# A change to a kernel

A Trainium2 kernel in Tile. Each change is traced through the code before it is run; then its result is given, and at the end why.

## The inputs

From the reference program:

~~~python
D_MODEL = 1024
BATCH = 1
SEQ = 1024
DEPTH = 1
N_MIXERS = 3
EPS = 1e-6
ATTN_GROUPS = ((128, 1), (512, 4), (2048, 16))
ATTN_N_GROUPS = len(ATTN_GROUPS)
ATTN_HEADS_PER_GROUP = 8
ATTN_HEAD_DIM = 64
ATTN_BLOCK = 128
ATTN_GROUP_WIDTH = ATTN_HEADS_PER_GROUP * ATTN_HEAD_DIM
ATTN_IN_WIDTH = ATTN_N_GROUPS * 3 * ATTN_GROUP_WIDTH
CONV_CHANNELS = D_MODEL
CONV_WIDTH = 31
HGRN_EXPAND = 128
HGRN_HEADS = D_MODEL // HGRN_EXPAND
HGRN_KEY_DIM = HGRN_HEADS * HGRN_EXPAND
HGRN_HEAD_V = D_MODEL // HGRN_HEADS
HGRN_VALUE_DIM = HGRN_HEADS * HGRN_HEAD_V
HGRN_CHUNK = 64
FFN_HIDDEN = 2816
FFN_CONV_WIDTH = 3
N_ATTN_LAYERS = len(range(0, DEPTH, N_MIXERS))
N_CONV_LAYERS = len(range(1, DEPTH, N_MIXERS))
N_HGRN_LAYERS = len(range(2, DEPTH, N_MIXERS))
kernel_name = "hybrid_dilated_attn_conformer_hgrn2_trunk"
_drawn_inputs = setup_inputs
def setup_inputs(seed: int = 0) -> dict:
    key = jax.random.key(seed)
    ks = iter(jax.random.split(key, 32))
    D = D_MODEL
    F2 = 2 * FFN_HIDDEN
    def nrm(shape, scale):
        return scale * jax.random.normal(next(ks), shape, jnp.float32)
    def gain(shape):
        return 1.0 + nrm(shape, 0.02)
    return {
        "x": nrm((BATCH, SEQ, D), 1.0),
        "mixer_norm": gain((DEPTH, D)),
        "ffn_norm": gain((DEPTH, D)),
        "attn_w_in": nrm((N_ATTN_LAYERS, D, ATTN_IN_WIDTH), D ** -0.5),
        "attn_q_gain": gain((N_ATTN_LAYERS, ATTN_N_GROUPS, ATTN_HEAD_DIM)),
        "attn_k_gain": gain((N_ATTN_LAYERS, ATTN_N_GROUPS, ATTN_HEAD_DIM)),
        "attn_w_out": nrm((N_ATTN_LAYERS, ATTN_GROUP_WIDTH, D), ATTN_GROUP_WIDTH ** -0.5),
        "conv_w_in": nrm((N_CONV_LAYERS, D, 2 * CONV_CHANNELS), D ** -0.5),
        "conv_b_in": nrm((N_CONV_LAYERS, 2 * CONV_CHANNELS), 0.02),
        "conv_dw_w": nrm((N_CONV_LAYERS, CONV_WIDTH, CONV_CHANNELS), CONV_WIDTH ** -0.5),
        "conv_dw_b": nrm((N_CONV_LAYERS, CONV_CHANNELS), 0.02),
        "conv_ln_g": gain((N_CONV_LAYERS, CONV_CHANNELS)),
        "conv_ln_b": nrm((N_CONV_LAYERS, CONV_CHANNELS), 0.02),
        "conv_w_out": nrm((N_CONV_LAYERS, CONV_CHANNELS, D), CONV_CHANNELS ** -0.5),
        "conv_b_out": nrm((N_CONV_LAYERS, D), 0.02),
        "hgrn_w_in": nrm((N_HGRN_LAYERS, D, 2 * HGRN_KEY_DIM + 2 * HGRN_VALUE_DIM), D ** -0.5),
        "hgrn_lb_logits": nrm((DEPTH, HGRN_KEY_DIM), 1.0),
        "hgrn_norm_g": gain((N_HGRN_LAYERS, HGRN_VALUE_DIM)),
        "hgrn_w_out": nrm((N_HGRN_LAYERS, HGRN_VALUE_DIM, D), HGRN_VALUE_DIM ** -0.5),
        "ffn_w_up": nrm((DEPTH, D, F2), D ** -0.5),
        "ffn_conv_w": nrm((DEPTH, FFN_CONV_WIDTH, F2), FFN_CONV_WIDTH ** -0.5),
        "ffn_conv_b": nrm((DEPTH, F2), 0.02),
        "ffn_w_down": nrm((DEPTH, FFN_HIDDEN, D), FFN_HIDDEN ** -0.5),
    }
def setup_inputs(seed=0):
    import zlib
    import numpy as np
    out = dict(_drawn_inputs(seed))
    spreads = {}
    factors = {'mixer_norm': 8.0,
     'ffn_norm': 3.78,
     'attn_q_gain': 8.0,
     'attn_k_gain': 8.0,
     'ffn_conv_b': 3.773}
    for name, (base, spread) in spreads.items():
        noise = np.random.default_rng([zlib.crc32(name.encode()), seed]).standard_normal(out[name].shape)
        drawn = base * np.exp(spread * noise) if base else spread * noise
        out[name] = __import__('jax').numpy.asarray(drawn.astype(out[name].dtype))
    for name, factor in factors.items():
        out[name] = (out[name] * factor).astype(out[name].dtype)
    return out
~~~

## The kernel

This version passes the check below. Parts that the changes do not touch are left out, as marked.

~~~python
from contextlib import ExitStack
import concourse.bass as bass
import concourse.tile as tile
from concourse import mybir
from concourse.masks import make_identity
from concourse._compat import with_exitstack
F32 = mybir.dt.float32
F32R = mybir.dt.float32r
I32 = mybir.dt.int32
AF = mybir.ActivationFunctionType
ALU = mybir.AluOpType
AX = mybir.AxisListType
PSUM = bass.MemoryType.PSUM
DRAM = bass.MemoryType.DRAM
P = 128
S = 1024
D = 1024
KT = D // P
NH = 8
DH = 64
GW = NH * DH
F = 2816
NF = F // P
EPS = 1e-6
NEG = -1e30
WA = 11
WB = 10
LA = 2
T = dict(v=2.6, vs=0.85, w=3.1, norm=-0.2, val=0.6, kept=3.2, scale=2.5, hT=4.2, hs=4.45, sc=6.45,
# ... lines 30 to 33 left out
def trunk(ctx: ExitStack, tc: tile.TileContext, x, mixer_norm, ffn_norm, w_in, q_gain, k_gain,
          w_out, w_up, conv_w, conv_b, w_down, out):
    nc = tc.nc
    const = ctx.enter_context(tc.tile_pool(name="const", bufs=1))
    ident = const.tile([P, P], F32, name="ident")
    make_identity(nc, ident)
    gbc = const.tile([P, D], F32, name="gbc")
    half = const.tile([P, 8], F32, name="half")
    nc.gpsimd.memset(half, -0.5)
    mask = const.tile([P, 2, 2, P], F32, name="mask")
    qpos = const.tile([P, 2], F32, name="qpos")
    mask2 = const.tile([P, P], F32, name="mask2")
    cw = const.tile([P, 4, 2 * NF], F32, name="cw")
# ... lines 47 to 52 left out
    gains = const.tile([P, 6], F32, name="gains")
    dram = ctx.enter_context(tc.tile_pool(name="dram", bufs=1, space=DRAM))
    ud = {(g, hf): dram.tile([S, 264], F32, name=f"ud{g}{hf}") for g in range(3) for hf in range(2)}
    od = dram.tile([S, GW], F32, name="od")
    small = ctx.enter_context(tc.tile_pool(name="small", bufs=4))
    def rstd(ss, n, count):
        t = small.tile([P, 8], F32, name="ms")
        r = small.tile([P, 8], F32, name="rs")
        nc.gpsimd.tensor_scalar(t[:, :n], ss, 1.0 / count, EPS, op0=ALU.mult, op1=ALU.add)
        nc.gpsimd.tensor_tensor(r[:, :n], t[:, :n], half[:, :n], op=ALU.pow)
        return r[:, :n]
    pw = tc.tile_pool(name="pw", bufs=1, side="left", reuse_waits="tile")
    AW = pw.__enter__()
    hh = AW.tile([P, KT + 1, S], F32R, name="hh")
    hl = AW.tile([P, KT + 1, S], F32R, name="hl")
    pa = tc.tile_pool(name="pa", bufs=1, side="right", reuse_waits="tile")
    A = pa.__enter__()
    pq = tc.tile_pool(name="pq", bufs=1, space=PSUM, side="left", reuse_waits="tile")
    PQ = pq.__enter__()
    ppa = tc.tile_pool(name="ppa", bufs=1, space=PSUM, side="right", reuse_waits="tile")
    PA = ppa.__enter__()
    class Normed:
        def __init__(self, i, xt):
            self.i, self.xt = i, xt
            self.n = A.tile([P, D], F32, name="xn", tag="sm", bufs=2)
            ss = small.tile([P, 1], F32, name="ss1")
            nc.scalar.activation(self.n, xt, AF.Square, accum_out=ss)
            self.r = rstd(ss, 1, D)
        def scale(self):
            nc.vector.scalar_tensor_tensor(self.n, self.xt, self.r, gbc, op0=ALU.mult, op1=ALU.mult)
        def turn(self, q):
            pt = PA.tile([P, 4, P], F32, name="xT", tag="s", bufs=2)
            for j in range(4):
                kt = 4 * q + j
                nc.tensor.transpose(pt[:, j], self.n[:, kt * P:(kt + 1) * P], ident)
            dst = (slice(None), slice(4 * q, 4 * q + 4), slice(self.i * P, (self.i + 1) * P))
            nc.scalar.copy(hh[dst], pt)
            nc.vector.tensor_sub(hl[dst], pt, hh[dst].bitcast(F32))
    slot0 = {2: 0, 1: 8, 0: 7}
    def toks(g, t, k, c):
        return t[:, (k + slot0[g]) % (KT + 1), c * P:(c + 1) * P]
    def reorder(g, k):
        for t, copy in ((hh, nc.scalar.copy if k % 2 else nc.vector.tensor_copy), (hl, nc.gpsimd.tensor_copy)):
# ... lines 96 to 101 left out
            else:
                src = src.rearrange("p (r b e c n) -> p b c e r n", r=4, b=2, e=2, c=4)
                dst = dst.rearrange("p (b c e r n) -> p b c e r n", r=4, b=2, e=2, c=4)
                for b in range(2):
                    for e in range(2):
                        copy(dst[:, b, :, e], src[:, b, :, e])
    def rows(g, t, c):
        t = t.rearrange("(n r) c -> r n c", r=8)
        if g == 0:
            return t[:, c * 16:(c + 1) * 16]
        if g == 1:
            r, b = divmod(c, 2)
            return t[r::4, b * 64:(b + 1) * 64]
        return t[c]
    units = [(2, 0), (2, 1), (1, 0), (1, 1), (0, 0), (0, 1)]
    last = {4: 0, 5: 1}
    Ws = {}
    def load_x(i):
        xt = A.tile([P, D], F32, name="xt", tag="wraw", bufs=4)
        nc.sync.dma_start(xt, rows(2, x, i))
        return xt
    raws = {}
    def load_raw(u, kt):
        g, hf = units[u]
        if u == 0 and kt in (3, 4):
            raw = A.tile([P, D], F32, name="raw0", tag="wraw", bufs=4)[:, :768]
            raw = raw.rearrange("p (t c) -> p t c", t=3)
        else:
            raw = AW.tile([P, 3, 256], F32, name="raw", bufs=3)
        src = w_in[kt * P:(kt + 1) * P, g * 3 * GW:(g + 1) * 3 * GW]
        nc.sync.dma_start(raw, src.rearrange("p (t c) -> p t c", t=3)[:, :, hf * 256:(hf + 1) * 256])
        raws[u, kt] = raw
    def load_w(u, kt):
        w = AW.tile([P, 2, 768], F32R, name="w", bufs=WA)
        rv = raws[u, kt].rearrange("p t c -> p (t c)")
        nc.scalar.copy(w[:, 0], rv)
        (nc.vector if kt in (0, 2, 4, 5, 7) else nc.gpsimd).tensor_sub(w[:, 1], rv, w[:, 0].bitcast(F32))
        Ws[u, kt] = w
    class Block:
        def __init__(self, u, n):
            self.u = u
            self.g, self.hf = units[u]
            self.c = n
            self.has_prev = n > 0 if self.g == 0 else self.g == 1 and n % 2 == 1
            self.prev = None
            self.pT, self.pt = {}, {}
        def project(self, k):
            if k == 0:
                self.qk = PQ.tile([P, 512], F32, name="qk", bufs=2)
            a, b = toks(self.g, hh, k, self.c), toks(self.g, hl, k, self.c)
            w = Ws[self.u, k]
            nc.tensor.matmul(self.qk, a, w[:, 0, :512], start=k == 0, stop=False)
            nc.tensor.matmul(self.qk, a, w[:, 1, :512], start=False, stop=False)
            nc.tensor.matmul(self.qk, b, w[:, 0, :512], start=False, stop=k == KT - 1)
        def project_v(self, k):
            if k == 0:
                self.vp = PA.tile([P, 256], F32, name="vp", bufs=1)
            a, b = toks(self.g, hh, k, self.c), toks(self.g, hl, k, self.c)
            w = Ws[self.u, k]
            nc.tensor.matmul(self.vp, a, w[:, 0, 512:], start=k == 0, stop=False)
            nc.tensor.matmul(self.vp, a, w[:, 1, 512:], start=False, stop=False)
            nc.tensor.matmul(self.vp, b, w[:, 0, 512:], start=False, stop=k == KT - 1)
        def norm(self):
            self.qn = A.tile([P, 8, DH], F32, name="qn", bufs=2)
            nc.scalar.activation(self.qn.rearrange("p h d -> p (h d)"), self.qk, AF.Square)
            ss = small.tile([P, 8], F32, name="ss8")
            nc.vector.tensor_reduce(ss, self.qn, axis=AX.X, op=ALU.add)
            self.r = rstd(ss, 8, DH)
        def scale(self):
            nc.vector.tensor_tensor(self.qn, self.qk.rearrange("p (h d) -> p h d", d=DH),
                                    self.r[:, :, None].to_broadcast([P, 8, DH]), op=ALU.mult)
        def values(self):
            self.v = v = A.tile([P, 4, 2, DH], F32R, name="v", bufs=4)
            vv = self.vp.rearrange("p (h d) -> p h d", h=4)
            nc.scalar.copy(v[:, :, 0], vv)
            nc.vector.tensor_sub(v[:, :, 1], vv, v[:, :, 0].bitcast(F32))
        def own(self, z, e):
            hd = slice(e * DH, (e + 1) * DH)
            if self.has_prev:
                return self.kT[hd, z, :, P:]
            return self.kT[hd, z].rearrange("p a (e k) -> p a e k", e=2)[:, :, e]
        def kept(self):
            self.kT = kT = A.tile([P, 2, 2, 2 * P], F32R, name="kT", bufs=2)
# ... lines 185 to 195 left out
        def heads_T(self):
            self.tr = PA.tile([P, 4, P], F32, name="tr", tag="tr", bufs=2)
            for j in range(4):
                nc.tensor.transpose(self.tr[:, j], self.qn[:, 2 * j:2 * j + 2], ident)
        def heads_split(self):
            g, tr = self.g, self.tr
            self.qT = qT = A.tile([P, 2, 2, P], F32R, name="qT", bufs=2)
# ... lines 203 to 216 left out
        def scores(self):
            self.lo = lo = 0 if self.has_prev else P
            self.nk = 2 if self.has_prev else 1
            sc = [PA.tile([P, 2, 2 * P], F32, name=f"s{e}", tag="s", bufs=2) for e in range(2)]
# ... lines 221 to 235 left out
        def softmax(self):
            g, hf, c, lo, src = self.g, self.hf, self.c, self.lo, self.src
            if self.u not in last:
                st = A.tile([P, 264], F32, name="ust", bufs=2)
            else:
                self.mt = A.tile([P, 3, 264], F32, name="mt", bufs=2)
# ... lines 242 to 245 left out
            self.sm = sm = A.tile([P, 4, 2 * P], F32, name="sm", tag="sm", bufs=2)
# ... lines 247 to 253 left out
        def weights_T(self, p):
            lo, nk = self.lo, self.nk
            self.pt[p] = pt = PA.tile([P, 2, nk, P], F32, name="pt", tag="tr", bufs=2)
            for e in range(2):
                for j in range(nk):
                    nc.tensor.transpose(pt[:, e, j], self.sm[:, 2 * p + e, lo + j * P:lo + (j + 1) * P],
                                        ident)
        def weights_split(self, p):
            nk, pt = self.nk, self.pt[p]
            self.pT[p] = pT = A.tile([P, 2, 2, nk, P], F32R, name="pT", tag="pt", bufs=2)
            nc.scalar.copy(pT[:, 0], pt)
            nc.vector.tensor_sub(pT[:, 1], pt, pT[:, 0].bitcast(F32))
        def attend(self, p):
            nk, pT = self.nk, self.pT[p]
            vs = (self.prev.v, self.v) if self.has_prev else (self.v,)
            if p == 0:
                self.uo = PA.tile([P, 4, 2, DH], F32, name="u", bufs=1)
# ... lines 271 to 278 left out
        def finish(self):
            g, hf, c, st, uo = self.g, self.hf, self.c, self.st, self.uo
            nc.vector.tensor_reduce(st[:, 0:256].rearrange("p (h d) -> p h d", h=4),
                                    uo.rearrange("p h z d -> p h d z"), axis=AX.X, op=ALU.add)
            if self.u in last:
                self.merge()
            else:
                nc.sync.dma_start(rows(g, ud[g, hf], c), st)
        def merge_weights(self):
            if self.u not in last:
                return
            mt = self.mt
            nm = small.tile([P, 4], F32, name="nm")
            neg, sums = mt[:, :, 256:260], mt[:, :, 260:264]
            nc.vector.tensor_reduce(nm, neg.rearrange("p g h -> p h g"), axis=AX.X, op=ALU.min)
            e = small.tile([P, 3, 4], F32, name="e")
            nc.vector.tensor_tensor(e, nm[:, None, :].to_broadcast([P, 3, 4]), neg, op=ALU.subtract)
            nc.scalar.activation(e, e, AF.Exp)
            z3 = small.tile([P, 3, 4], F32, name="z3")
            nc.gpsimd.tensor_tensor(z3, e, sums, op=ALU.mult)
            z = small.tile([P, 4], F32, name="z")
            nc.gpsimd.tensor_add(z, z3[:, 0], z3[:, 1])
            nc.gpsimd.tensor_add(z, z, z3[:, 2])
            self.e, self.z = e, z
        def merge_others(self):
            if self.u not in last:
                return
            mt = self.mt
            rz = small.tile([P, 4], F32, name="rz")
            nc.vector.reciprocal(rz, self.z)
            self.f = f = small.tile([P, 3, 4], F32, name="f")
            nc.gpsimd.tensor_tensor(f, self.e, rz[:, None, :].to_broadcast([P, 3, 4]), op=ALU.mult)
            self.o3 = o3 = [mt[:, gg, 0:256].rearrange("p (h d) -> p h d", h=4) for gg in range(2)]
            for gg in range(2):
                nc.gpsimd.tensor_tensor(o3[gg], o3[gg], f[:, gg, :, None].to_broadcast([P, 4, DH]),
                                        op=ALU.mult)
            nc.gpsimd.tensor_add(o3[0], o3[0], o3[1])
        def merge(self):
            hf = self.hf
            o = A.tile([P, 4, DH], F32, name="o", bufs=2)
            nc.vector.tensor_tensor(o, self.st[:, 0:256].rearrange("p (h d) -> p h d", h=4),
                                    self.f[:, 2, :, None].to_broadcast([P, 4, DH]), op=ALU.mult)
            nc.gpsimd.tensor_add(o, o, self.o3[0])
            nc.sync.dma_start(rows(self.g, od, self.c)[..., hf * 256:(hf + 1) * 256],
                              o.rearrange("p h d -> p (h d)"))
    plan = []
    def at(t, f, *args):
        plan.append((t, len(plan), f, args))
    xs = {}
    def get_x(i):
        xs[i] = load_x(i)
    def get_gain():
        nc.sync.dma_start(gbc, mixer_norm.to_broadcast([P, D]))
    def first(i):
        xs[i] = Normed(i, xs[i])
    def tp_gains():
        grow = A.tile([P, 4, P], F32, name="grow", tag="qn", bufs=2)[:6, 0]
        for t in range(2):
            nc.sync.dma_start(grow[0:3, t * DH:(t + 1) * DH], q_gain)
            nc.sync.dma_start(grow[3:6, t * DH:(t + 1) * DH], k_gain)
        tp = PA.tile([P, 512], F32, name="tp", tag="tr", bufs=2)
        nc.tensor.transpose(tp[:, :6], grow, ident[:6, :6])
        nc.vector.tensor_scalar(gains[:, 0:3], tp[:, 0:3], DH ** -0.5, None, op0=ALU.mult)
        nc.vector.tensor_copy(gains[:, 3:6], tp[:, 3:6])
    def make_masks():
        places = A.tile([P, 8, P], F32, name="kpos", tag="wraw", bufs=4)
        kpos, kint = places[:, 0:2], places[:, 2:4].bitcast(I32)
        nc.gpsimd.iota(kint[:, 0], pattern=[[1, 8], [8, 16]], base=0, channel_multiplier=0)
        nc.gpsimd.iota(kint[:, 1], pattern=[[1, 2], [2, 64]], base=0, channel_multiplier=0)
        nc.gpsimd.tensor_copy(kpos, kint)
        kp = PA.tile([P, 4, P], F32, name="kp", tag="tr", bufs=2)
        for g in range(2):
            nc.tensor.transpose(kp[:, g], kpos[:, g], ident)
        nc.vector.tensor_copy(qpos, kp[:, 0:2, 0])
        for g in range(2):
            for j, beyond in enumerate((ALU.is_lt, ALU.is_gt)):
                nc.vector.tensor_scalar(mask[:, g, j], kpos[:, g], qpos[:, g:g + 1], NEG, op0=beyond,
                                        op1=ALU.mult)
    blocks = [Block(u, n) for u in range(6) for n in range(8)]
    early = [(-20, -19.6, -19.35, -18), (-19.1, -17.8, -17.65, .5)]
    for i in range(8):
        t = early[i] if i < 2 else (8 * i - 12, 8 * i + T["xf"], 8 * i + T["xs"], 8 * i + T["xt"])
        at(t[0], get_x, i)
        at(t[1], first, i)
        at(t[2], lambda i: xs[i].scale(), i)
        at(t[3], lambda i: xs[i].turn(0), i)
# ... lines 365 to 371 left out
    SP = WA - KT
    for u in range(6):
        wt = {}
        for kt in range(KT):
            if u == 0:
                t = lead = (-19.5, -19.3, -19.2)[kt] if kt < 3 else -18 + .1 * kt
            elif kt < SP:
                t = 64 * u - 32 + T["wp"] + 4 * kt
                lead = t - 3
# ... lines 381 to 385 left out
            at(t, load_w, u, kt)
    for i, b in enumerate(blocks):
        b.prev = blocks[i - 1] if b.has_prev else None
        for k in range(KT):
            at(8 * i + k, b.project, k)
            at(8 * i + T["vs"] * k + T["v"], b.project_v, k)
        e = 8 * i + 8
        for name, (step, *args) in dict(
                norm=(b.norm,), val=(b.values,), kept=(b.kept,), scale=(b.scale,), hT=(b.heads_T,),
                hs=(b.heads_split,), sc=(b.scores,), sm=(b.softmax,), w0=(b.weights_T, 0),
                ws0=(b.weights_split, 0), w1=(b.weights_T, 1), ws1=(b.weights_split, 1),
                mw=(b.merge_weights,), a0=(b.attend, 0), a1=(b.attend, 1), mo=(b.merge_others,),
                fin=(b.finish,)).items():
            late = not b.has_prev and (T["bd"] if name in ("sc", "sm") else T["bh"] if name in ("hT", "hs") else 0)
            at(e + T[name] + late, step, *args)
    N = 8 * len(blocks)
    xd = dram.tile([S, D], F32, name="xd")
    gd = dram.tile([F, S], F32, name="gd")
    class M:
        wo, ol, oT, x1, n2, h, pt = {}, {}, {}, {}, {}, {}, {}
    def wide(name):
        return M.B.tile([P, D], F32, name=name, tag="wide", bufs=11)
    def ring(name, shape):
        return M.B.tile(shape, F32R, name=name, tag="ring", bufs=12)
    def load_wo(kt):
        M.wo[kt] = A.tile([P, D], F32, name="wraw", tag="wraw", bufs=4)
        nc.sync.dma_start(M.wo[kt], w_out[kt * P:(kt + 1) * P, :])
    def second_phase():
        nonlocal pw
        pw.__exit__(None, None, None)
        pw = tc.tile_pool(name="pb", bufs=1, side="left", reuse_waits="tile")
        M.B = pw.__enter__()
        nc.sync.dma_start(gbc, ffn_norm.to_broadcast([P, D]))
    def split(raw, name, eng):
        h, l = (ring(name + z, list(raw.shape)) for z in "hl")
        nc.scalar.copy(h, raw)
        eng.tensor_sub(l, raw, h.bitcast(F32))
        return h, l
    def split_wo(kt):
        M.wo[kt] = split(M.wo[kt], "wo", nc.gpsimd if kt == 1 else nc.vector)
    def load_x1(i):
        M.x1[i] = wide("x1")
        nc.sync.dma_start(M.x1[i], x[i * P:(i + 1) * P, :])
    def load_o(i):
        if i < 2:
            ol = A.tile([P, GW], F32, name="ol", tag="qn", bufs=2)
        else:
            ol = wide("ol")[:, :GW]
        nc.sync.dma_start(ol, od[i * P:(i + 1) * P, :])
        M.ol[i] = ol
    def turn_o(i):
        tr = PA.tile([P, 4, P], F32, name="otr", tag="vp", bufs=1)
        for j in range(4):
            nc.tensor.transpose(tr[:, j], M.ol[i][:, j * P:(j + 1) * P], ident)
        M.oT[i] = oT = ring("oT", [P, 2, 4, P])
        nc.scalar.copy(oT[:, 0], tr)
        nc.vector.tensor_sub(oT[:, 1], tr, oT[:, 0].bitcast(F32))
    def out_project(i, hf):
        y = PQ.tile([P, 512], F32, name="y", tag="qk", bufs=2)
        oT = M.oT[i]
        cs = slice(hf * 512, (hf + 1) * 512)
        for kt in range(4):
            wh, wl = M.wo[kt]
            nc.tensor.matmul(y, oT[:, 0, kt], wh[:, cs], start=kt == 0, stop=False)
            nc.tensor.matmul(y, oT[:, 0, kt], wl[:, cs], start=False, stop=False)
            nc.tensor.matmul(y, oT[:, 1, kt], wh[:, cs], start=False, stop=kt == 3)
        x1 = M.x1[i]
        nc.vector.tensor_add(x1[:, cs], x1[:, cs], y)
    def norm2(i):
        M.n2[i] = n = wide("xn")
        ss = small.tile([P, 1], F32, name="ss1")
        nc.scalar.activation(n, M.x1[i], AF.Square, accum_out=ss)
        r = rstd(ss, 1, D)
        nc.vector.scalar_tensor_tensor(n, M.x1[i], r, gbc, op0=ALU.mult, op1=ALU.mult)
        nc.sync.dma_start(xd[i * P:(i + 1) * P, :], M.x1[i])
    def turn2(i, q):
        if q == 0:
            M.h[i] = wide("h").rearrange("p (k t) -> p k t", t=P)
        M.pt[i, q] = pt = PA.tile([P, 4, P], F32, name="xT", tag="s", bufs=2)
        for j in range(4):
            kt = 4 * q + j
            nc.tensor.transpose(pt[:, j], M.n2[i][:, kt * P:(kt + 1) * P], ident)
        if q == 0 or i % 2 == 0:
            nc.scalar.copy(M.h[i][:, 4 * q:4 * q + 4], pt)
    def make_b1():
        M.b1 = [M.B.tile([P, 2, 4, 512], F32R, name=f"b1{z}", bufs=1) for z in range(2)]
    def make_bt():
        ppe = tc.tile_pool(name="pe", bufs=1, side="right", reuse_waits="tile")
        M.pe = ppe
        M.E = ppe.__enter__()
        M.bt = [M.E.tile([P, 5, 4, 512], F32R, name=f"bt{z}", bufs=1) for z in range(2)]
    def put(dst, src, eng):
        nc.scalar.copy(dst[0], src)
        eng.tensor_sub(dst[1], src, dst[0].bitcast(F32))
    def even(i):
        c = slice(i // 2 * P, (i // 2 + 1) * P)
        put([b[:, :, :, c] for b in M.b1], M.h[i].rearrange("p (a k) t -> p a k t", a=2), nc.gpsimd)
    def odd(i, step, eng=None):
        c = slice(i // 2 * P, (i // 2 + 1) * P)
        e, o = M.h[i - 1], M.h[i]
        e0, e1, o0, o1 = e[:, :4], e[:, 4:], o[:, :4], o[:, 4:]
        if step == 0:
            x0, x1 = M.pt[i, 0], M.pt[i, 1]
            nc.vector.tensor_sub(e0, x0, e0)
            nc.vector.tensor_sub(o0, x1, o0)
            nc.vector.tensor_sub(o1, x1, e0)
            put([b[:, 4, :, c] for b in M.bt], x1, nc.vector)
            nc.vector.tensor_sub(e1, e1, o1)
        elif step == 1:
            put([b[:, 0:2, :, c] for b in M.bt], e.rearrange("p (a k) t -> p a k t", a=2), eng)
        else:
            put([b[:, 2:4, :, c] for b in M.bt], o.rearrange("p (a k) t -> p a k t", a=2), eng)
    def conv_consts(step):
        if step == 0:
            M.crow = wide("crow").rearrange("p (k j) -> p k j", j=P)[:, :4]
            nc.sync.dma_start(M.crow[:2 * NF, 0:3], conv_w.rearrange("k (j p) -> j k p", p=P))
            nc.sync.dma_start(M.crow[:2 * NF, 3], conv_b.rearrange("o (j p) -> (o j) p", p=P))
            return
        cp = PA.tile([P, 4, 2 * NF], F32, name="cp", tag="tr", bufs=2)
        for k in range(4):
            nc.tensor.transpose(cp[:, k], M.crow[:2 * NF, k], ident[:2 * NF, :2 * NF])
        nc.vector.tensor_copy(cw, cp)
    class Pair:
        def __init__(self, n):
            self.n = n
            self.acc = {}
        def load(self):
            self.raw = []
            for j in (self.n, self.n + NF):
                r = wide("uraw").rearrange("p (k f) -> p k f", f=P)
                nc.sync.dma_start(r, w_up[:, j * P:(j + 1) * P].rearrange("(k p) f -> p k f", p=P))
                self.raw.append(r)
        def first(self):
            self.X = split(self.raw[0], "wx", nc.gpsimd)
        def sums(self, step):
            g, r = self.raw
            if step == 0:
                self.sy = s = wide("sy").rearrange("p (k f) -> p k f", f=P)
                nc.vector.tensor_add(s[:, :4], r[:, :4], r[:, 4:])
                nc.vector.tensor_sub(s[:, 4:], s[:, :4], g[:, :4])
            else:
                self.sz = s = wide("sz").rearrange("p (k f) -> p k f", f=P)
                nc.vector.tensor_sub(s[:, :4], g[:, 4:], self.sy[:, 4:])
                nc.vector.tensor_sub(s[:, 4:], g[:, :4], r[:, :4])
        def second(self):
            self.Y = split(self.sy, "wy", nc.gpsimd)
        def third(self):
            self.Z = split(self.sz, "wz", nc.gpsimd)
        def fourth(self):
            v = ring("wv", [P, 2, 4, P])
            put([v[:, 0], v[:, 1]], self.raw[1][:, 4:], nc.gpsimd)
            self.V = v[:, 0], v[:, 1]
        def product(self, p):
            W, s, (b, j), bank, begin = {
                1: ("X", 0, ("b1", 0), "a", True), 2: ("X", 4, ("b1", 1), "b", True),
                5: ("Y", 0, ("bt", 0), "c", True), 6: ("Y", 4, ("bt", 3), "a", False),
                3: ("Z", 0, ("bt", 4), "c", False), 7: ("Z", 4, ("bt", 2), "a", False),
                4: ("V", 0, ("bt", 1), "a", False)}[p]
            if begin:
                pool, tag, bufs = (M.PL, "b", 2) if bank == "b" or self.n == 0 and bank == "a" else (M.PR, bank, 3)
                self.acc[bank] = pool.tile([P, 512], F32, name="u" + bank, tag=tag, bufs=bufs)
            acc, w, a = self.acc[bank], getattr(self, W), getattr(M, b)
            for k in range(4):
                for n, (z, y) in enumerate(((0, 0), (0, 1), (1, 0))):
                    nc.tensor.matmul(acc, w[z][:, s + k], a[y][:, j, k], start=begin and k == 0 and n == 0,
                                     stop=k == 3 and n == 2, skip_group_check=True)
            self.evict(p)
        def part(self, name):
            return M.E.tile([P, 512], F32, name=name, tag="part", bufs=4)
        def evict(self, p):
            acc = self.acc
            if p == 1:
                self.p1 = self.part("p1")
                nc.scalar.copy(self.p1, acc["a"])
            elif p == 2:
                u = wide("ug")
                self.ug, self.g4 = u, u.rearrange("p (j e t) -> p e j t", e=2, t=P)
                nc.vector.tensor_add(self.g4[:, 0], self.four(self.p1), self.four(acc["b"]))
            elif p == 5:
                self.p5 = self.part("p5")
                nc.scalar.copy(self.p5, acc["c"])
            elif p == 6:
                self.u2 = self.part("u2")
                nc.scalar.copy(self.u2, acc["a"])
            elif p == 3:
                nc.vector.tensor_add(self.g4[:, 1], self.four(self.u2), self.four(acc["c"]))
            elif p == 7:
                u = wide("uu")
                self.uu, self.u4 = u, u.rearrange("p (j e t) -> p e j t", e=2, t=P)
                nc.vector.tensor_add(self.u4[:, 1], self.four(self.p5), self.four(acc["a"]))
            else:
                nc.scalar.copy(self.u4[:, 0], self.four(acc["a"]))
        @staticmethod
        def four(t):
            return t.rearrange("p (j t) -> p j t", t=P)
        def conv(self, up):
            u, j = (self.uu, self.n + NF) if up else (self.ug, self.n)
            c = wide("c")
            nc.scalar.activation(c, u, AF.Identity, scale=cw[:, 2, j:j + 1], bias=cw[:, 3, j:j + 1])
            for k in (1, 2):
                nc.vector.scalar_tensor_tensor(c[:, k:], u[:, :S - k], cw[:, 2 - k, j:j + 1], c[:, k:],
                                               op0=ALU.mult, op1=ALU.add)
            if up:
                self.cu = c
            else:
                self.cg = c
        def silu(self):
            nc.scalar.activation(self.cg, self.cg, AF.Silu)
        def gate(self):
            nc.vector.tensor_mul(self.cu, self.cg, self.cu)
            nc.sync.dma_start(gd[self.n * P:(self.n + 1) * P, :], self.cu)
    pairs = [Pair(n) for n in range(NF)]
    at(N + 1.05, second_phase)
    at(N + 1.06, make_b1)
    for kt in range(4):
        at(N - 12, load_wo, kt)
        at(N + T[f"so{kt}"], split_wo, kt)
    order = [0, 1, 2, 3, 4, 6, 5, 7]
    for p, i in enumerate(order):
        t = N + T["t0"] + 6 * p
        at(t - 8 if i < 2 else t - 7, load_o, i)
# ... lines 607 to 615 left out
        if i % 2 == 0:
            at(t + 12.2, even, i)
        elif i < 5:
            at(t + 9.35, odd, i, 0)
            at(t + 14.6, odd, i, 1, nc.gpsimd)
            at(t + 14.7, odd, i, 2, nc.vector)
    t = N + T["t0"] + 42
    at(N + 15, lambda: pa.__exit__(None, None, None))
    at(N + 15.1, make_bt)
    at(t - 20, conv_consts, 0)
    at(t - 12, conv_consts, 1)
    at(t - 10, pairs[0].load)
    at(t - 3, pairs[0].first)
    at(t + 3, pairs[1].load)
    def left_banks():
        pq.__exit__(None, None, None)
        M.pl = tc.tile_pool(name="pl", bufs=1, space=PSUM, side="left", reuse_waits="tile")
        M.PL = M.pl.__enter__()
    at(t + 6.4, left_banks)
    ET = mybir.EngineType
    ctx.enter_context(tc.manual_schedule(engines={ET.PE, ET.Activation, ET.DVE, ET.Pool}))
    for _, _, f, args in sorted(plan, key=lambda x: x[:2]):
        f(*args)
    raws = {}
    def load_down(m):
        h, f = divmod(m, NF)
        w, g = wide("draw"), wide("graw")[:, :512]
        nc.sync.dma_start(w, w_down[f * P:(f + 1) * P, :])
        nc.sync.dma_start(g, gd[f * P:(f + 1) * P, h * 512:(h + 1) * 512])
        raws[m] = w, g
    ready = {}
    def split_down(m):
        w, g = raws.pop(m)
        gs = ring("g", [P, 2, 512])
        put([gs[:, 0], gs[:, 1]], g, nc.vector)
        ready[m] = gs, split(w, "wd", nc.gpsimd)
    def down(acc, m, i, first, last):
        gs, (wh, wl) = ready[m]
        ts = slice(i * P, (i + 1) * P)
        for o in range(2):
            y, cs = acc[i, o], slice(o * 512, (o + 1) * 512)
            nc.tensor.matmul(y, gs[:, 0, ts], wh[:, cs], start=first, stop=False)
            nc.tensor.matmul(y, gs[:, 0, ts], wl[:, cs], start=False, stop=False)
            nc.tensor.matmul(y, gs[:, 1, ts], wh[:, cs], start=False, stop=last)
    p0, p1, p2 = pairs[:3]
    odd(5, 0)
    p1.first()
    p0.product(1)
    p0.product(2)
    p2.load()
# ... lines 666 to 668 left out
    odd(7, 0)
    ppa.__exit__(None, None, None)
    M.pr = tc.tile_pool(name="pr", bufs=1, space=PSUM, side="right", reuse_waits="tile")
    M.PR = M.pr.__enter__()
    odd(5, 2, nc.gpsimd)
    p1.product(1)
    p2.first()
    p1.product(2)
    p0.sums(0)
    p0.second()
    odd(7, 1, nc.vector)
    p2.product(1)
    odd(7, 2, nc.gpsimd)
    p0.sums(1)
    p2.product(2)
    p0.third()
    p0.product(5)
    p0.fourth()
    p1.sums(0)
    p0.product(6)
    p1.second()
    p1.sums(1)
    p0.product(3)
    p0.conv(False)
    p1.third()
    p0.product(7)
    p0.silu()
    p1.product(5)
    p0.product(4)
    p1.fourth()
    p0.conv(True)
    pairs[3].load()
    p1.product(6)
    p2.sums(0)
    p0.gate()
    p2.second()
    p1.product(3)
    p2.sums(1)
    p1.product(7)
    p1.conv(False)
    p2.third()
    p1.silu()
    p2.product(5)
    p1.product(4)
    p1.conv(True)
    p2.fourth()
    p2.product(6)
    pairs[3].first()
    p1.gate()
    p2.product(3)
    pairs[3].sums(0)
    p2.product(7)
    p2.conv(False)
    pairs[3].sums(1)
    for n in range(3, NF + 1):
        old, p, new = pairs[n - 1], *((pairs + [None] * 3)[n:n + 2])
        if p:
            p.product(1)
            p.second()
        if new:
            new.load()
        old.silu()
        old.product(4)
        old.conv(True)
        if p is None:
            split_down(1)
            old.gate()
            break
        p.product(2)
        p.third()
        if not new:
            load_down(0)
        p.product(5)
        old.gate()
        p.fourth()
        if not new:
            load_down(1)
        p.product(6)
        if new:
            new.first()
        else:
            split_down(0)
            load_down(2)
        p.product(3)
        if new:
            new.sums(0)
        p.product(7)
        p.conv(False)
        if new:
            new.sums(1)
    AHEAD, TAIL = 3, 3
    for h in range(2):
        acc = {}
        for n, (i, o) in enumerate([(i, o) for i in range(4) for o in range(2)]):
            pool, tag, bufs = (M.PL, "b", 2) if n < 2 else (M.PR, "ac"[n % 2], 3)
            acc[i, o] = pool.tile([P, 512], F32, name="y", tag=tag, bufs=bufs)
        for f in range(NF):
            m = h * NF + f
            if m + AHEAD < 2 * NF:
                load_down(m + AHEAD)
            if m + AHEAD - 1 < 2 * NF:
                split_down(m + AHEAD - 1)
            if f == NF - 4:
                xt = []
                for i in range(4):
                    xt.append(wide("x2"))
                    r = (4 * h + i) * P
                    nc.sync.dma_start(xt[i], xd[r:r + P, :])
            if f < NF - TAIL:
                for i in range(4):
                    down(acc, m, i, f == 0, False)
        for i in range(4):
            for f in range(NF - TAIL, NF):
                down(acc, h * NF + f, i, False, f == NF - 1)
            r = (4 * h + i) * P
            for o in range(2):
                cs = slice(o * 512, (o + 1) * 512)
                nc.vector.tensor_add(xt[i][:, cs], xt[i][:, cs], acc[i, o])
                if h == 1 and i == 3:
                    nc.sync.dma_start(out[r:r + P, cs], xt[i][:, cs])
            if h == 0 or i < 3:
                nc.sync.dma_start(out[r:r + P, :], xt[i])
    for p in (M.pr, M.pl, M.pe, pw):
        p.__exit__(None, None, None)
_INS = ["x", "mixer_norm", "ffn_norm", "attn_w_in", "attn_q_gain", "attn_k_gain", "attn_w_out",
        "ffn_w_up", "ffn_conv_w", "ffn_conv_b", "ffn_w_down"]
_SQUEEZE = {"x", "attn_w_in", "attn_q_gain", "attn_k_gain", "attn_w_out", "ffn_w_up", "ffn_conv_w",
            "ffn_w_down"}
def kernel(**inputs):
    import numpy as np
    import concourse.bacc as bacc
    from concourse.bass_utils import run_bass_kernel_spmd
    nc = bacc.Bacc("TRN2", target_bir_lowering=False, num_devices=1, dynamic_dma_scratch_size=1024)
    arrays, args = {}, []
    for name in _INS:
# ... lines 804 to 808 left out
        args.append(nc.dram_tensor(f"in_{name}", a.shape, mybir.dt.from_np(a.dtype),
                                   kind="ExternalInput").ap())
    o = nc.dram_tensor("out", (S, D), F32, kind="ExternalOutput").ap()
    with tile.TileContext(nc) as tc:
        trunk(tc, *args, o)
    r = run_bass_kernel_spmd(nc, [arrays], core_ids=[0])
    return r.results[0]["out"].reshape(1, S, D)
~~~

## The check

Each version is built for the chip and then run in the instruction-level simulator with its race detector on. The run must end, and the outputs must be finite and agree with the reference within bounds. A version can fail by a data race, a semaphore race, a deadlock, NaN or inf, wrong values, a read of memory that it has not written, or a refusal by the build. The simulator fills memory that was never written with NaN and refuses most reads of bytes that still belong to an earlier tile. Tile gives a tile its slot at its first write; tiles of one tag take their slots in the order in which the code first writes them, while other ready work may be reordered; a deadlock over slots is found when the kernel is built. The race detector takes semaphore waits and drains, with what follows from them, as order. Queue order serves between TensorE's matmuls and transposes, except in the row-tile case below; on another engine it does not order a compute instruction's write after an earlier compute instruction's read, whatever the distance. It also counts as data races, when nothing orders them, two engines on one PSUM bank and 32-partition quadrant, reads included; two matmuls from different row tiles of one tiling mode into one bank and quadrant; and two Pool instructions in which different Q7 cores both read or both write the same 16 partitions, the cores being counted from each operand's start partition. A wait on an engine's compute instruction covers its earlier compute instructions. Most reads of SBUF or PSUM bytes last written under another tensor's name are refused, padding included.

## Change 1, to the kernel above

~~~diff
--- before.py
+++ after.py
@@ -400,11 +400,14 @@
             at(e + T[name] + late, step, *args)
     N = 8 * len(blocks)
     xd = dram.tile([S, D], F32, name="xd")
-    gd = dram.tile([F, S], F32, name="gd")
+    gd = {name: dram.tile([F // 2, w], F32, name="gd" + name)
+          for name, w in dict(e=512, o=S, s=S, s3=512, s4=512).items()}
     class M:
         wo, ol, oT, x1, n2, h, pt = {}, {}, {}, {}, {}, {}, {}
     def wide(name):
-        return M.B.tile([P, D], F32, name=name, tag="wide", bufs=11)
+        return M.B.tile([P, D], F32, name=name, tag="wide", bufs=9)
+    def held(name):
+        return M.B.tile([P, D], F32, name=name, tag="held", bufs=2)
     def ring(name, shape):
         return M.B.tile(shape, F32R, name=name, tag="ring", bufs=12)
     def load_wo(kt):
@@ -430,7 +433,7 @@
         if i < 2:
             ol = A.tile([P, GW], F32, name="ol", tag="qn", bufs=2)
         else:
-            ol = wide("ol")[:, :GW]
+            ol = held("ol")[:, :GW]
         nc.sync.dma_start(ol, od[i * P:(i + 1) * P, :])
         M.ol[i] = ol
     def turn_o(i):
@@ -452,7 +455,7 @@
         x1 = M.x1[i]
         nc.vector.tensor_add(x1[:, cs], x1[:, cs], y)
     def norm2(i):
-        M.n2[i] = n = wide("xn")
+        M.n2[i] = n = held("xn")
         ss = small.tile([P, 1], F32, name="ss1")
         nc.scalar.activation(n, M.x1[i], AF.Square, accum_out=ss)
         r = rstd(ss, 1, D)
@@ -460,7 +463,7 @@
         nc.sync.dma_start(xd[i * P:(i + 1) * P, :], M.x1[i])
     def turn2(i, q):
         if q == 0:
-            M.h[i] = wide("h").rearrange("p (k t) -> p k t", t=P)
+            M.h[i] = (held if i == 7 else wide)("h").rearrange("p (k t) -> p k t", t=P)
         M.pt[i, q] = pt = PA.tile([P, 4, P], F32, name="xT", tag="s", bufs=2)
         for j in range(4):
             kt = 4 * q + j
@@ -468,7 +471,9 @@
         if q == 0 or i % 2 == 0:
             nc.scalar.copy(M.h[i][:, 4 * q:4 * q + 4], pt)
     def make_b1():
-        M.b1 = [M.B.tile([P, 2, 4, 512], F32R, name=f"b1{z}", bufs=1) for z in range(2)]
+        M.pb1 = tc.tile_pool(name="b1", bufs=1, side="left", reuse_waits="tile")
+        b1 = M.pb1.__enter__()
+        M.b1 = [b1.tile([P, 2, 4, 512], F32R, name=f"b1{z}", bufs=1) for z in range(2)]
     def make_bt():
         ppe = tc.tile_pool(name="pe", bufs=1, side="right", reuse_waits="tile")
         M.pe = ppe
@@ -509,6 +514,7 @@
         def __init__(self, n):
             self.n = n
             self.acc = {}
+            self.rows = slice(n // 2 * P, (n // 2 + 1) * P)
         def load(self):
             self.raw = []
             for j in (self.n, self.n + NF):
@@ -520,7 +526,7 @@
         def sums(self, step):
             g, r = self.raw
             if step == 0:
-                self.sy = s = wide("sy").rearrange("p (k f) -> p k f", f=P)
+                self.sy = s = (held if self.n == 0 else wide)("sy").rearrange("p (k f) -> p k f", f=P)
                 nc.vector.tensor_add(s[:, :4], r[:, :4], r[:, 4:])
                 nc.vector.tensor_sub(s[:, 4:], s[:, :4], g[:, :4])
             else:
@@ -580,7 +586,7 @@
             return t.rearrange("p (j t) -> p j t", t=P)
         def conv(self, up):
             u, j = (self.uu, self.n + NF) if up else (self.ug, self.n)
-            c = wide("c")
+            c = held("c") if up else wide("c")
             nc.scalar.activation(c, u, AF.Identity, scale=cw[:, 2, j:j + 1], bias=cw[:, 3, j:j + 1])
             for k in (1, 2):
                 nc.vector.scalar_tensor_tensor(c[:, k:], u[:, :S - k], cw[:, 2 - k, j:j + 1], c[:, k:],
@@ -593,7 +599,25 @@
             nc.scalar.activation(self.cg, self.cg, AF.Silu)
         def gate(self):
             nc.vector.tensor_mul(self.cu, self.cg, self.cu)
-            nc.sync.dma_start(gd[self.n * P:(self.n + 1) * P, :], self.cu)
+            if self.n % 2 == 0:
+                nc.sync.dma_start(gd["e"][self.rows], self.cu[:, :512])
+            else:
+                nc.sync.dma_start(gd["o"][self.rows], self.cu)
+        def outer(self, step):
+            if self.n % 2 == 0:
+                return
+            e, o = pairs[self.n - 1].cu, self.cu
+            a, b = gbc[:, :512], gbc[:, 512:]
+            s3 = mask.rearrange("p a b c -> p (a b c)")
+            if step == 0:
+                nc.vector.tensor_add(a, e[:, 512:], o[:, 512:])
+                nc.vector.tensor_sub(s3, e[:, :512], e[:, 512:])
+                nc.sync.dma_start(gd["s3"][self.rows], s3)
+            else:
+                nc.vector.tensor_sub(b, a, e[:, :512])
+                nc.vector.tensor_sub(o[:, :512], o[:, :512], b)
+                nc.sync.dma_start(gd["s"][self.rows], gbc)
+                nc.sync.dma_start(gd["s4"][self.rows], o[:, :512])
     pairs = [Pair(n) for n in range(NF)]
     at(N + 1.05, second_phase)
     at(N + 1.06, make_b1)
@@ -636,27 +660,71 @@
     ctx.enter_context(tc.manual_schedule(engines={ET.PE, ET.Activation, ET.DVE, ET.Pool}))
     for _, _, f, args in sorted(plan, key=lambda x: x[:2]):
         f(*args)
-    raws = {}
+    NK = NF // 2
+    steps = [(p, k) for p in (1, 2, 6, 5, 7, 3, 4) for k in range(NK)]
+    G, W, ready = {}, {}, {}
+    gsrc = {1: ("e", 0), 2: ("o", 0), 6: ("s", 512), 5: ("s", 0), 7: ("s3", 0), 3: ("s4", 0), 4: ("o", 512)}
+    def quarter(name, k, pool):
+        W[name, k] = w = pool.tile([P, 512], F32, name="w" + name, bufs=NK)
+        r, c = (2 * k + int(name[1]) - 1) * P, (int(name[2]) - 1) * 512
+        nc.sync.dma_start(w, w_down[r:r + P, c:c + 512])
     def load_down(m):
-        h, f = divmod(m, NF)
-        w, g = wide("draw"), wide("graw")[:, :512]
-        nc.sync.dma_start(w, w_down[f * P:(f + 1) * P, :])
-        nc.sync.dma_start(g, gd[f * P:(f + 1) * P, h * 512:(h + 1) * 512])
-        raws[m] = w, g
-    ready = {}
-    def split_down(m):
-        w, g = raws.pop(m)
+        p, k = steps[m]
+        if p == 1:
+            quarter("B11", k, M.RL)
+        name, c = gsrc[p]
+        G[m] = g = wide("graw")[:, :512]
+        nc.sync.dma_start(g, gd[name][k * P:(k + 1) * P, c:c + 512])
+        if p == 2:
+            quarter("B21", k, M.RR)
+            quarter("B12", k, M.RR)
+        elif p == 6:
+            quarter("B22", k, M.RR)
+    def split_down(m, eng=None):
+        eng = eng or nc.vector
+        p, k = steps[m]
+        if p == 6:
+            W["T2", k] = M.RR.tile([P, 512], F32, name="wT2", bufs=NK)
+            nc.vector.tensor_sub(W["T2", k], W["B22", k], W["B11", k])
+        elif p == 7:
+            nc.vector.tensor_sub(W["B12", k], W["B22", k], W["B12", k])
+        elif p == 4:
+            nc.vector.tensor_sub(W["T2", k], W["B21", k], W["T2", k])
+        ws = ring("wd", [P, 2, 512])
+        put([ws[:, 0], ws[:, 1]], W[{1: "B11", 2: "B21", 6: "T2", 5: "B11", 7: "B12", 3: "B22", 4: "T2"}[p], k], eng)
         gs = ring("g", [P, 2, 512])
-        put([gs[:, 0], gs[:, 1]], g, nc.vector)
-        ready[m] = gs, split(w, "wd", nc.gpsimd)
-    def down(acc, m, i, first, last):
-        gs, (wh, wl) = ready[m]
+        put([gs[:, 0], gs[:, 1]], G.pop(m), nc.vector)
+        ready[m] = gs, ws
+        if p == 2:
+            nc.vector.tensor_sub(W["B11", k], W["B12", k], W["B11", k])
+    def down(m, i):
+        (p, k), (gs, ws) = steps[m], ready[m]
+        y = acc[p in (2, 5, 3), i]
         ts = slice(i * P, (i + 1) * P)
-        for o in range(2):
-            y, cs = acc[i, o], slice(o * 512, (o + 1) * 512)
-            nc.tensor.matmul(y, gs[:, 0, ts], wh[:, cs], start=first, stop=False)
-            nc.tensor.matmul(y, gs[:, 0, ts], wl[:, cs], start=False, stop=False)
-            nc.tensor.matmul(y, gs[:, 1, ts], wh[:, cs], start=False, stop=last)
+        f = k == 0 and p in (1, 2, 5)
+        for n, (z, w) in enumerate(((0, 0), (0, 1), (1, 0))):
+            nc.tensor.matmul(y, gs[:, z, ts], ws[:, w], start=f and n == 0, stop=k == NK - 1 and n == 2,
+                             skip_group_check=True)
+    X = {}
+    ends = {1: (0, (0, 0), False), 2: (1, 1, True), 6: (0, (0, 1), False), 5: (1, (1, 1), False),
+            7: (0, 5, True), 3: (1, 6, True), 4: (0, (1, 0), True)}
+    def quadrant(a, i):
+        r, c = ends[a][1]
+        return slice((4 * r + i) * P, (4 * r + i + 1) * P), slice(c * 512, (c + 1) * 512)
+    def load_x2(p, i):
+        if p == 6:
+            X[p, i] = x = M.RL.tile([P, 512], F32, name="x6", bufs=4)
+        else:
+            if i % 2 == 0:
+                X[p] = held("x2")
+            X[p, i] = x = X[p][:, i % 2 * 512:(i % 2 + 1) * 512]
+        nc.sync.dma_start(x, xd[quadrant(p, i)])
+    def sum_up(p, i):
+        b, a, done = ends[p]
+        a = a if isinstance(a, int) else p
+        nc.vector.tensor_add(X[a, i], X[a, i], acc[b, i])
+        if done:
+            nc.sync.dma_start(out[quadrant(a, i)], X[a, i])
     p0, p1, p2 = pairs[:3]
     odd(5, 0)
     p1.first()
@@ -715,6 +783,7 @@
     p2.product(6)
     pairs[3].first()
     p1.gate()
+    p1.outer(0)
     p2.product(3)
     pairs[3].sums(0)
     p2.product(7)
@@ -727,19 +796,24 @@
             p.second()
         if new:
             new.load()
+        pairs[n - 2].outer(1)
         old.silu()
         old.product(4)
         old.conv(True)
         if p is None:
-            split_down(1)
+            split_down(1, nc.gpsimd)
             old.gate()
             break
         p.product(2)
         p.third()
         if not new:
+            M.pb1.__exit__(None, None, None)
+            M.rl = tc.tile_pool(name="rl", bufs=1, side="left", reuse_waits="tile")
+            M.RL = M.rl.__enter__()
             load_down(0)
         p.product(5)
         old.gate()
+        old.outer(0)
         p.fourth()
         if not new:
             load_down(1)
@@ -747,7 +821,7 @@
         if new:
             new.first()
         else:
-            split_down(0)
+            split_down(0, nc.gpsimd)
             load_down(2)
         p.product(3)
         if new:
@@ -756,39 +830,36 @@
         p.conv(False)
         if new:
             new.sums(1)
-    AHEAD, TAIL = 3, 3
-    for h in range(2):
-        acc = {}
-        for n, (i, o) in enumerate([(i, o) for i in range(4) for o in range(2)]):
-            pool, tag, bufs = (M.PL, "b", 2) if n < 2 else (M.PR, "ac"[n % 2], 3)
-            acc[i, o] = pool.tile([P, 512], F32, name="y", tag=tag, bufs=bufs)
-        for f in range(NF):
-            m = h * NF + f
-            if m + AHEAD < 2 * NF:
-                load_down(m + AHEAD)
-            if m + AHEAD - 1 < 2 * NF:
-                split_down(m + AHEAD - 1)
-            if f == NF - 4:
-                xt = []
-                for i in range(4):
-                    xt.append(wide("x2"))
-                    r = (4 * h + i) * P
-                    nc.sync.dma_start(xt[i], xd[r:r + P, :])
-            if f < NF - TAIL:
-                for i in range(4):
-                    down(acc, m, i, f == 0, False)
-        for i in range(4):
-            for f in range(NF - TAIL, NF):
-                down(acc, h * NF + f, i, False, f == NF - 1)
-            r = (4 * h + i) * P
-            for o in range(2):
-                cs = slice(o * 512, (o + 1) * 512)
-                nc.vector.tensor_add(xt[i][:, cs], xt[i][:, cs], acc[i, o])
-                if h == 1 and i == 3:
-                    nc.sync.dma_start(out[r:r + P, cs], xt[i][:, cs])
-            if h == 0 or i < 3:
-                nc.sync.dma_start(out[r:r + P, :], xt[i])
-    for p in (M.pr, M.pl, M.pe, pw):
+    M.pe.__exit__(None, None, None)
+    M.rr = tc.tile_pool(name="rr", bufs=1, side="right", reuse_waits="tile")
+    M.RR = M.rr.__enter__()
+    AHEAD, LEAD, TAIL = 5, 2, 3
+    acc = {}
+    for n, (b, i) in enumerate([(b, i) for b in range(2) for i in range(4)]):
+        pool, tag, bufs = (M.PL, "b", 2) if n < 2 else (M.PR, "ac"[n % 2], 3)
+        acc[b, i] = pool.tile([P, 512], F32, name="y", tag=tag, bufs=bufs)
+    load_down(3)
+    load_down(4)
+    for m, (p, k) in enumerate(steps):
+        if m + AHEAD < len(steps):
+            load_down(m + AHEAD)
+        if m + LEAD < len(steps):
+            split_down(m + LEAD)
+        if m in (1, 2):
+            pairs[-1].outer(m - 1)
+        if k == NK - 4 and p in (1, 6, 5, 4):
+            for i in range(4):
+                load_x2(p, i)
+        if m > NK and 1 <= k <= 4:
+            sum_up(steps[m - NK][0], k - 1)
+        if m < len(steps) - TAIL:
+            for i in range(4):
+                down(m, i)
+    for i in range(4):
+        for n in range(len(steps) - TAIL, len(steps)):
+            down(n, i)
+        sum_up(4, i)
+    for p in (M.pr, M.pl, M.rr, M.rl, pw):
         p.__exit__(None, None, None)
 _INS = ["x", "mixer_norm", "ffn_norm", "attn_w_in", "attn_q_gain", "attn_k_gain", "attn_w_out",
         "ffn_w_up", "ffn_conv_w", "ffn_conv_b", "ffn_w_down"]
~~~

### Trace

1. Diff in order.
- `gd` becomes five DRAM tiles with 1408 rows each.
- `wide` goes 11 to 9 and `held` (2 slots) is new. It takes `ol` for i≥2, `xn`, `h` of 7, `sy` of pair 0, the `up` conv tile, and later `x2`.
- `b1` gets its own left pool.
- `gate` stores into `gd["e"]`/`gd["o"]`. `outer` uses `gbc` and `mask` as scratch.
- The down projection becomes seven products over 11 k steps, with weights in new pools `rl` and `rr` and accumulators `acc[b, i]`.
- The pool exits are changed to match.

2. Is the algebra right? Tokens are halved and F is interleaved by 128-row blocks: A11 = e[:, :512], A12 = o[:, :512], A21 and A22 the upper halves.
- `outer(0)` gives a = A21+A22 (S1) and s3 = A11-A21 (S3).
- `outer(1)` gives b = S1-A11 (S2) and o[:, :512]-b = A12-S2 (S4).
- `gd["s"]` holds S1 at column 0 and S2 at 512. `gsrc` picks 6→512 and 5→0, which agrees.
- `quarter("B21", k)` reads rows (2k+1)·128 and columns 0..511, the odd block that pairs with `o`.

3. Weights. After the p=2 split, B11 becomes B12-B11 = T1; its plain use at p=1 is earlier. At p=6, T2 = B22-T1. p=5 uses T1. At p=7, B12 becomes B22-B12 = T3. p=3 uses B22. At p=4, T2 becomes B21-T2 = -T4. Each operand has been loaded: B21 and B12 with p=2, B22 with p=6.

4. Accumulators. `acc[0]` takes P1, +P6, +P7, -A22·T4; `acc[1]` takes P2, then P5 (start), +P3.
- C11 = P1+P2, collected in X[1].
- X[6] = P1+P6, then P5+P3 is added: C12.
- X[5] = P5, then P1+P6+P7 is added: C22.
- The last `acc[0]` is C21. The quadrants in `ends` match.

5. Does a start flag or a reuse destroy a sum? `sum_up` for product p runs during the next product, k=1..4. That product writes the other bank set, and the one after it returns to p's set.
- At m=12..15, `acc[0]` is read while p=2 writes `acc[1]`; p=6 starts at m=22.
- At m=23..26, `acc[1]` is read before p=5 restarts it at m=33.
- p=6 goes on without start. The Trainium skill's PSUM page says bits stay set until the next first_mm there, and that reads do not alter them. Each acc tile fills a whole bank, so no other group's start clears it.

6. Banks: n=0,1 take tag `b`; n=2,4,6 tag `a`; n=3,5,7 tag `c`. That is 2+3+3 = 8, first written in increasing n within each tag. Pair 21's bank tiles are all evicted in code before m=0.

7. Space, in bytes per partition.
- `wide`+`held` = 11 tiles of 4096, unchanged.
- `b1` was 2·16384 = 32768. `rl` is 11·2048 + 4·2048 = 30720, so it fits.
- `pe` was 2·40960 + 4·2048 = 90112. `rr` is 4 names·11·2048 = 90112, equal.
- Are the closed pools finished? `pb1` exits at n=21 after `p.product(2)`, the last reader of `b1`. `pe` exits after product(4) of pair 21. The first `rr` write is `load_down(11)` at m=6. Left order is pb, then b1/rl; the final exits unwind rl before pw.

8. Do nine `wide` slots suffice?
- Prologue at `p1.product(2)`: raws of p0, p1, p2 (6), ug0, h6, ug1 = 9, with h4 and h5 done after `odd(5, 2)`. It fits exactly, since h7 is held.
- Next: `odd(7, 1, nc.vector)` frees h6 before `p0.sums(1)` takes sz0: 9. p0's raw[0] is then freed and ug2 makes 9. `p0.third` and `p0.fourth` leave 7, sy1 and sz1 bring it to 9, then 7 remain. c0 gives 8.
- `p2.load()` may find too few slots, but it waits only for h4/h5 and x1 users, which come ahead of `p2.first`.
- Middle trip (n=10): uu, cg, raw1, sy, sz = 5. `second` frees sy, `new.load` gives 6, and the peak stays 6.
- Tail: loads run 5 ahead and splits 2 ahead, about 4 `graw`.

9. `held`, two slots. xn7 and h7 coexist. sy0 follows turn2(7), which `odd(7, 0)` has consumed. cu0 needs h7 free, after `odd(7, 2)`; cu1 needs sy0 free, after `p0.second` and `p0.sums(1)`. Could cu2 overwrite cu0 before S2 is formed? No: cu2 waits for a held slot, and cu0's last reader, `pairs[n - 2].outer(1)` at n=3, stands before `old.conv(True)` of pair 2, so that slot can come free. For pair 21, outer runs at m=1,2 and the first `held("x2")` comes at m=7. X[1] ends at m=26 and X[5] starts at p=5, k=7 (m=40); it ends in p=3, before X[4] at p=4, k=7.

10. Can `ol` and `xn` lock in `held`? ol for position p is loaded at t-7 and last read by turn_o near t. The lines timing norm2 and turn2 are left out, as are some T values. If norm2's ScalarE write waits for turn_o, that transpose needs the older `oT` copy and DMA data, neither of which comes later than norm2. No cycle shows in print, though this remains open.

11. Scratch: `gbc` is last read by norm2(7), which precedes `odd(7, 0)`, and `mask` only serves attention. Both hold enough floats (1024 and 512) and are written in full before the DMA reads them. Later rewrites wait on those DMAs through Tile's dependency tracking. The `gd["o"]` store of cu precedes the in-place `o[:, :512]` write in code, so it saves A12.

12. DRAM reads: `gd["e"]` for k=10 is loaded at m=10, after pair 20's gate. `gd["s"]` for k=10 is loaded as m=32, in trip 27, after outer(1) at trip 2. `gd["o"]` for k=10 is m=21, after pair 21's gate. No row is read before it is written.

13. Ring: 12 slots. Each step takes two and three steps are live, 6 to 8 in all. At the transition p21's X, Y, Z, V make 7, falling as its products finish. GpSimd touches only SBUF in `split_down`, and all operands start at partition 0. Float32r moving operands are 512 columns, one bank.

14. Weighing: the algebra, bank reuse and space all close. The riskiest new access is the in-place use of pair n-2's `cu` tile, with pair n-3's in the other of the two held slots, closed by `pairs[n - 2].outer(1)` before `old.conv(True)`. The remaining risk is a slot cycle in `held` or `wide` around the unprinted norm2 times. The forecast is a pass.

Verdict before the run: it passes the check (chance of passing: 85 in 100).

### Result

The version passed the check.

## Why change 1 passed

A near version deadlocked:

~~~text
DeadlockException: Deadlock detected!
Tile sy_7778 (needed by I-7779, InstTensorTensor from kernel.py::530) is waiting for a slot of tag 'wide' of pool 'pb' (bufs=9); all of that tag's slots are held by h_7591, ug_7712, ug_7776, uraw_7493, uraw_7495, uraw_7645, uraw_7647, uraw_7714, uraw_7716.
If the tiles on a line above must be live at the same time, raise bufs= for their tag or give some of them another tag.
  line 883, in kernel: with tile.TileContext(nc) as tc:
~~~

From that version to this one:

~~~diff
--- before.py
+++ after.py
@@ -527,5 +527,5 @@
             g, r = self.raw
             if step == 0:
-                self.sy = s = wide("sy").rearrange("p (k f) -> p k f", f=P)
+                self.sy = s = (held if self.n == 0 else wide)("sy").rearrange("p (k f) -> p k f", f=P)
                 nc.vector.tensor_add(s[:, :4], r[:, :4], r[:, 4:])
                 nc.vector.tensor_sub(s[:, 4:], s[:, :4], g[:, :4])
~~~

The tightest place is pair 0's `sy`. `wide` drops from 11 slots to 9. When `p0.sums(0)` runs, just after `p1.product(2)`, six `uraw` tiles (two each for `p0`, `p1`, `p2`), two `ug` tiles and one `h` are live: nine. That is the near version's holder list. The `h` is likely that of i=6, because `odd(7, 1, nc.vector)` still has to read `M.h[6]`, and the code writes it after `p0.sums(0)` and `p0.second()`. The hand-written schedule keeps that order, so with `wide("sy")` the sum waits for a slot whose release stands behind it. Tile finds the cycle at build.

`(held if self.n == 0 else wide)("sy")` moves only this tile to the two-slot `held` tag. One slot there is `h` of i=7, placed by `(held if i == 7 else wide)("h")`. The other was the last `xn`, whose final readers are the transposes of `turn2(7)`, ahead of `odd(7, 0)`. So `sy` gets a slot without waiting on later code. `sz` may stay in `wide`, since `p0.sums(1)` comes after `odd(7, 1, nc.vector)` has released the `h`. The rule comes from the message and the stated check: tiles live together need their own slots.

On a chip. No chip run of this version is shown, and a pass in the simulator leaves that open.

The trace in hindsight. Steps 8 and 9 decided it. Step 8 counts the same nine holders as the message, and step 9 places pair 0's `sy` in `held` after `turn2(7)`. Neither says that a tenth `wide` tile at `p0.sums(0)` would deadlock, and step 14 ranks the `cu` reuse as riskiest instead, so the trace holds the facts but not the emphasis. Step 12 is false in "is loaded at m=10": with `AHEAD` = 5, `load_down(10)` runs in trip 5, still after pair 20's gate. Step 10 left the `ol`/`xn` order open because its timing lines are left out; the pass shows the build finds no slot cycle there. Step 11's claim that `mask` serves only attention also rested on left-out lines.

To carry over. When a change cuts a tag's `bufs` under a manual schedule, list the live tiles at each first write in the start-up code by an engine that the schedule lists, and check that the release of the slot it needs does not stand behind it in the engine's order. Here nine slots were already full at `p0.sums(0)`.
